# A change to a kernel

A Trainium2 kernel in Tile. Each change is traced through the code before it is run; then its result is given, and at the end why.

## The inputs

From the reference program:

~~~python
D_MODEL = 1024
BATCH = 1
SEQ = 128
DEPTH = 1
DEC_BATCH = 1
DEC_SEQ = 1024
PAST_LEN = 256
GRID_W = 64
EPS = 1e-6
A_HEADS = 4
A_HEAD_DIM = 128
A_WIDTH = A_HEADS * A_HEAD_DIM
CHUNK = 128
MLA_HEADS = 4
QK_NOPE = 128
QK_ROPE = 64
V_HEAD = 128
B_WIDTH = MLA_HEADS * V_HEAD
Q_RANK = 256
KV_RANK = 128
AXIS_PAIRS = QK_ROPE // 4
ROPE_THETA = 10000.0
Q_BLOCK = 128
ATTN_SCALE = 1.0 / math.sqrt(QK_NOPE + QK_ROPE)
IN_WIDTHS = (A_WIDTH, A_WIDTH, A_WIDTH, Q_RANK, KV_RANK, QK_ROPE, B_WIDTH)
IN_WIDTH = 3 * A_WIDTH + Q_RANK + KV_RANK + QK_ROPE + B_WIDTH
MIX_WIDTH = A_WIDTH + B_WIDTH
kernel_name = 'hymba_chunkmlp_mla_diffusion_step'
_drawn_inputs = setup_inputs
def setup_inputs(seed: int = 0) -> dict:
    key = jax.random.key(seed)
    ks = jax.random.split(key, 20)
    def nrm(k, shape, scale=1.0):
        return jax.random.normal(k, shape, jnp.float32) * scale
    return {
        'x_prompt': nrm(ks[0], (BATCH, SEQ, D_MODEL)),
        'x_sample': nrm(ks[1], (DEC_BATCH, DEC_SEQ, D_MODEL)),
        'cache_ckv': nrm(ks[2], (DEC_BATCH, DEPTH, PAST_LEN, KV_RANK)),
        'cache_krope': nrm(ks[3], (DEC_BATCH, DEPTH, PAST_LEN, QK_ROPE)),
        'c': nrm(ks[4], (DEC_BATCH, D_MODEL)),
        'c_ctx': nrm(ks[5], (D_MODEL,)),
        'norm_g': 1.0 + nrm(ks[6], (DEPTH, D_MODEL), 0.02),
        'w_ada': nrm(ks[7], (DEPTH, D_MODEL, 3 * D_MODEL), D_MODEL ** -0.5),
        'b_ada': nrm(ks[8], (DEPTH, 3 * D_MODEL), 0.01),
        'w_in': nrm(ks[9], (DEPTH, D_MODEL, IN_WIDTH), D_MODEL ** -0.5),
        'w_s': nrm(ks[10], (DEPTH, A_HEADS, CHUNK, CHUNK), CHUNK ** -0.5),
        'b_s': nrm(ks[11], (DEPTH, A_HEADS, CHUNK), 0.02),
        'g_v': 1.0 + nrm(ks[12], (DEPTH, A_HEADS, A_HEAD_DIM), 0.02),
        'q_norm_g': 1.0 + nrm(ks[13], (DEPTH, Q_RANK), 0.02),
        'w_uq': nrm(ks[14], (DEPTH, Q_RANK, MLA_HEADS * (QK_NOPE + QK_ROPE)), Q_RANK ** -0.5),
        'kv_norm_g': 1.0 + nrm(ks[15], (DEPTH, KV_RANK), 0.02),
        'w_ukv': nrm(ks[16], (DEPTH, KV_RANK, MLA_HEADS * (QK_NOPE + V_HEAD)), KV_RANK ** -0.5),
        'w_o': nrm(ks[17], (DEPTH, MIX_WIDTH, D_MODEL), MIX_WIDTH ** -0.5),
        'final_g': 1.0 + nrm(ks[18], (D_MODEL,), 0.02),
    }
def setup_inputs(seed=0):
    import zlib
    import numpy as np
    out = dict(_drawn_inputs(seed))
    spreads = {}
    factors = {'cache_ckv': 7.759,
     'cache_krope': 8.0,
     'norm_g': 3.154,
     'b_ada': 5.478,
     'b_s': 65.832,
     'g_v': 73.047,
     'q_norm_g': 23.493,
     'kv_norm_g': 22.283,
     'final_g': 23.186}
    for name, (base, spread) in spreads.items():
        noise = np.random.default_rng([zlib.crc32(name.encode()), seed]).standard_normal(out[name].shape)
        drawn = base * np.exp(spread * noise) if base else spread * noise
        out[name] = __import__('jax').numpy.asarray(drawn.astype(out[name].dtype))
    for name, factor in factors.items():
        out[name] = (out[name] * factor).astype(out[name].dtype)
    return out
~~~

## The kernel

This version passes the check below. Parts that the changes do not touch are left out, as marked.

~~~python
import math
from contextlib import ExitStack
import concourse.bass as bass
import concourse.tile as tile
from concourse import mybir
from concourse.masks import make_identity
from concourse._compat import with_exitstack
F32 = mybir.dt.float32
F32R = mybir.dt.float32r
BF16 = mybir.dt.bfloat16
I32 = mybir.dt.int32
AF = mybir.ActivationFunctionType
# ... lines 13 to 15 left out
P = 128
# ... lines 17 to 43 left out
class Plan:
    def __init__(self):
        self.steps, self.made, self.free, self.resources = [], {}, {}, {}
    def add(self, key, eng, cost, fn, deps=(), prio=5.0, takes=(), gives=(), lag=0.1):
        self.steps.append((prio, len(self.steps), key, eng, cost, fn, tuple(deps), takes, gives, lag))
    def run(self):
# ... lines 50 to 53 left out
        while left:
# ... lines 55 to 58 left out
            for s in left:
                _, _, key, engs, cost, fn, deps, takes, gives, lag = s
                when = [(max(self.free[e.upper()], now) + (cost[n] if len(engs) > 1 else cost), n) for n, e in enumerate(engs)]
                eng = engs[min(when)[1]]
                if self.free[eng.upper()] > now + 1e-6 or any(self.made.get(d, 1e9) > now + 1e-6 for d in deps):
# ... lines 64 to 68 left out
                if len(engs) > 1:
                    cost = cost[engs.index(eng)]
                    fn(self.engines[eng.upper()])
                else:
                    fn()
                other = {"v": "G", "G": "V"}.get(eng)
                if other and now < self.shares[other] - 1e-6:
                    r = self.shares[other] - now
                    slow, fast = (0.36, 0.67) if eng == "v" else (0.67, 0.36)
# ... lines 78 to 85 left out
                eng = eng.upper()
                if other:
                    self.shares[eng] = now + cost
                self.free[eng] = now + cost
# ... lines 90 to 93 left out
                self.log.append((now, cost, eng, key))
# ... lines 95 to 104 left out
def tile_hymba_step(ctx: ExitStack, tc: tile.TileContext, I, O):
    nc = tc.nc
    V, S, G, T = nc.vector, nc.scalar, nc.gpsimd, nc.tensor
    def opened(name, bufs=1, space=None, side=None):
        kw = dict(name=name, bufs=bufs, reuse_waits="tile")
# ... lines 110 to 118 left out
        V.tensor_tensor(lo, src, f32(hi), op=ALU.subtract)
# ... lines 120 to 138 left out
    def rsqrt(pool, v, n, tag):
        r, ops = rsqrt_ops(pool, v, n, tag)
        for op in ops:
            op()
        return r
    def rsqrt_paced(pool, ssq, n, width, tag, then):
        v = pool.tile([P, n], F32, tag=f"{tag}v", name=f"{tag}v")
        r, ops = rsqrt_ops(pool, v, n, tag)
        later(0.0, lambda: V.tensor_scalar(v, ssq, 1.0 / width, EPS, op0=ALU.mult, op1=ALU.add))
# ... lines 148 to 150 left out
    def mean_eps(pool, ssq, n, width, tag):
        v = pool.tile([P, n], F32, tag=f"{tag}v", name=f"{tag}v")
        V.tensor_scalar(v, ssq, 1.0 / width, EPS, op0=ALU.mult, op1=ALU.add)
        return v
# ... lines 155 to 161 left out
    waiting = []
    def later(dt, fn):
        waiting.append((now[0] + dt, fn))
        waiting.sort(key=lambda w: w[0])
    def catch_up(until):
        at_ = now[0]
# ... lines 168 to 171 left out
        now[0] = at_
# ... lines 173 to 185 left out
    def need(*keys):
        at_ = now[0]
# ... lines 188 to 191 left out
        now[0] = at_
# ... lines 193 to 213 left out
    c_sm, sm = opened("sm", bufs=2, side="right")
    c_pt, pst = opened("pst", bufs=2, space=PSUM)
    c_pa, psa = opened("psa", bufs=6, space=PSUM)
# ... lines 217 to 229 left out
    at = pc.tile([P, 8, 2, 2], F32, tag="at", name="at")
# ... lines 231 to 239 left out
    c_va, va = opened("va", side="left")
    c_vb, vb = opened("vb", side="left")
# ... lines 242 to 247 left out
    def slot(i, name, shape, dt=F32):
        return (va if i in ("D0", "D1") else vb).tile([P] + shape, dt, tag=i, name=name)
# ... lines 250 to 254 left out
        a, c0 = areas[t // 4, k // 4], (t % 4) * P
        return a[:, k % 4, 0, c0 : c0 + P], a[:, k % 4, 1, c0 : c0 + P]
    def h_cols(k, c0, c1):
# ... lines 258 to 260 left out
        c0, c1 = c0 % 512, (c1 - 1) % 512 + 1
        return a[:, k % 4, 0, c0:c1], a[:, k % 4, 1, c0:c1]
# ... lines 263 to 267 left out
    def load_x(t, i):
        xt[t] = slot(f"X{i}", f"x{t}", [1024])
        nc.sync.dma_start(xt[t], I["x"][t])
    def load_x_aside(t):
        c0 = 2 * P * t - 9 * P
        xt[t] = mixA[:, :, c0 : c0 + 256]
        nc.sync.dma_start(xt[t], I["x"][t].rearrange("p (h c) -> p h c", h=4))
    def x_block(t, k):
        if len(xt[t].shape) == 3:
# ... lines 277 to 279 left out
        both = w1.tile([P, 2, n], F32R, tag=f"w{k}", name=f"{pre}{k}")
        h_, l_ = both[:, 0, :], both[:, 1, :]
        pool_copy(h_, raw)
        G.tensor_tensor(l_, raw, f32(h_), op=ALU.subtract)
        return h_, l_
    def matvec(acc, chunk, cond, k0=0):
        for i, rows in enumerate(chunk):
            kk = k0 + i
            sc = cs[:, cond, kk : kk + 1]
            if kk == 0:
                V.tensor_scalar(acc, rows, sc, None, op0=ALU.mult)
            else:
                V.scalar_tensor_tensor(acc, rows, sc, acc, op0=ALU.mult, op1=ALU.add)
    def load_ada(k):
        out = []
        both = slot(f"D{k % 3}", f"ada{k}", [8, 256])
        for hf_ in range(2):
            nc.sync.dma_start(both[:, 4 * hf_ : 4 * hf_ + 4, :], I["ada_ss"][k][:, hf_ * 4 : hf_ * 4 + 4, :])
        return [both[:, i, :] for i in range(8)]
    mps, rowsb = {}, {}
    def mod_rows(k):
        mps[k] = psa.tile([P, 512], F32, tag="acc", name=f"mod{k}")
        for i in range(2):
            for j in range(4):
                kk = 4 * i + j
                T.matmul(mps[k][32 * j : 32 * j + 32, 0:256], csp[:, kk, :], ada[k][kk], start=i == 0, stop=i == 1)
    def mod_copy(k, e=None):
        rowsb[k] = vb.tile([P, 256], F32, tag="acc", name=f"rows{k}", bufs=2)
        if e is S:
            S.copy(rowsb[k], mps[k][:, 0:256])
        else:
            V.tensor_copy(rowsb[k], mps[k][:, 0:256])
    def mod_cols(k):
        for c in range(2):
            T.matmul(mps[k][:, 256 + 2 * c : 258 + 2 * c], rowsb[k][:, c * P : (c + 1) * P], sel, start=True, stop=True)
    def mod_act(k):
        S.activation(at[:, k, :, 0], mps[k][:, 256:258], AF.Identity, bias=badaT[:, k, 0:1])
        S.activation(at[:, k, :, 1], mps[k][:, 258:260], AF.Identity, bias=gbias[:, k : k + 1], scale=normg[:, k : k + 1])
    def transposes(k, ts_, ps):
        for j, t in enumerate(ts_):
            T.transpose(ps[:, j * P : (j + 1) * P], x_block(t, k), ident)
    turns = [0]
    def modulate(k, c0, c1, ps, cond, hf=None, low=None):
        w = c1 - c0
        if hf is None:
            hf = w1.tile([P, 512], F32, tag=f"hf{turns[0] % 3}", name=f"hf{k}{c0}")
            turns[0] += 1
        hi, lo = h_cols(k, c0, c1)
        S.activation(hi, ps, AF.Identity, bias=at[:, k, cond, 0:1], scale=at[:, k, cond, 1:2])
        S.activation(hf[:, :w], ps, AF.Identity, bias=at[:, k, cond, 0:1], scale=at[:, k, cond, 1:2])
        if low is None:
            lo_of(lo, hf[:, :w], hi)
        else:
            low.append(lambda: lo_of(lo, hf[:, :w], hi))
    def v_terms(k, t, acc):
        a, b = h_of(k, t)
        T.matmul(acc, a, wvh[k], start=k == 0, stop=False)
        T.matmul(acc, a, wvl[k], start=False, stop=False)
        T.matmul(acc, b, wvh[k], start=False, stop=k == NK - 1)
    ada = {}
    def load_k(k):
        if k < NK:
            ada[k] = load_ada(k)
            load_wv(k)
    kvg = mc.tile([P, P], F32, tag="kvg", name="kvg")
    vacc = {}
    xps = {}
    def square(eng, t, out):
        junk = vb.tile([P, 1024], BF16, tag="junk" if eng is S else "junkV", name=f"junk{t}")
        if len(xt[t].shape) == 3:
            junk = junk.rearrange("p (h c) -> p h c", h=4)
        if eng is S:
            S.activation(junk, xt[t], AF.Square, accum_out=out)
        else:
            V.scalar_tensor_tensor(junk, xt[t], 1.0, xt[t], op0=ALU.mult, op1=ALU.mult, accum_out=out)
    def scale_x(eng, t, r):
        if eng is S:
            S.activation(xt[t], xt[t], AF.Copy, scale=r)
        elif eng is G:
            G.tensor_scalar(xt[t], xt[t], r, 0.0, op0=ALU.mult, op1=ALU.add)
# ... lines 360 to 367 stand in the diff
        V.tensor_scalar(w, v, -0.5, None, op0=ALU.mult)
        for _ in range(3):
            V.tensor_tensor(t, w, r, op=ALU.mult)
            V.tensor_tensor(t, t, r, op=ALU.mult)
            V.scalar_tensor_tensor(r, t, 1.5, r, op0=ALU.add, op1=ALU.mult)
        return r
    def first_stats(ts_, engs):
        ssq = vb.tile([P, 3], F32, tag="ssq", name=f"ssq{ts_[0]}", bufs=2)
        for j, t in enumerate(ts_):
# ... lines 377 to 387 stand in the diff
            v_terms(k, t, vacc[t])
    engines = {mybir.EngineType.PE, mybir.EngineType.Activation, mybir.EngineType.DVE, mybir.EngineType.Pool}
    with tc.manual_schedule(engines=engines):
        warm = psa.tile([P, 512], F32, tag="acc", name="warm")
        def keep_warm(n):
            for _ in range(n):
                T.matmul(warm[:, 0:P], ident, ones, start=True, stop=True)
        def modulation(k):
            mod_rows(k)
            mod_copy(k)
            mod_cols(k)
            mod_act(k)
        keep_warm(22)
# ... lines 401 to 410 stand in the diff
        mod_rows(0)
        mod_copy(0, S)
        for j, eng in enumerate((S, V, V)):
            scale_x(eng, j, r0[:, j : j + 1])
        wvh[0], wvl[0] = split_w1(0, wvr[0], 512, "v")
        mod_cols(0)
        mod_act(0)
        h_pe(0, 2)
        ssq1 = vb.tile([P, 3], F32, tag="ssq", name="ssq3", bufs=2)
# ... lines 420 to 427 stand in the diff
        mod_copy(1, S)
        mod_cols(1)
# ... lines 430 to 436 stand in the diff
        h_ev(0, 3)
        load_k(3)
        h_pe(1, 3)
        v_block(1, (0, 1, 2))
        wvh[2], wvl[2] = split_w1(2, wvr[2], 512, "v")
# ... lines 442 to 447 stand in the diff
        for k in range(2, NK):
            load_k(k + 2)
# ... lines 450 to 457 stand in the diff
                mod_rows(k + 1)
            v_block(k - 1, (2, 3) if k > 2 else (4,))
            h_ev(k, 0)
# ... lines 461 to 467 stand in the diff
                mod_act(k + 1)
            if k == 3:
                for t in (6, 7, 8):
                    load_x_aside(t)
            if k == 5:
                ssq2 = vb.tile([P, 3], F32, tag="ssq", name="ssq6", bufs=2)
# ... lines 474 to 482 stand in the diff
    c_mb, mb = opened("mb", side="right")
    mixB = mb.tile([P, 4, NT * P], F32, tag="mixB", name="mixB")
    c_zr, zr = opened("zr", side="right")
    zraw = zr.tile([P, NT, 448], F32, tag="zraw", name="zraw")
    ssz = zr.tile([P, NT, 2], F32, tag="ssz", name="ssz")
    wsT = vc.tile([P, 4, P], F32, tag="wsT", name="wsT")
    bsb = vc.tile([P, 4, P], F32, tag="bsb", name="bsb")
    nc.sync.dma_start(wsT, I["wsT"])
    nc.sync.dma_start(bsb, I["b_s"].broadcast_to([P, 512]))
    nc.sync.dma_start(kvg, I["kv_g"].broadcast_to([P, P]))
    plan = Plan()
    plan.engines = {"V": V, "G": G, "S": S}
    step = plan.add
    MP = 3, 3, 3, 3
    MQ = 1.2, 1.2, 0.5, 0.5
    VG, COST = "vG", (0.72, 1.25)
    VG2, COST2, HIGH2 = "v", 1.25, (1.05, 1.3)
    LOWL = 0.4
    SG, HIGH = "SG", (0.62, 0.75)
    def rounded(e, out, in_):
        S.copy(out, in_) if e is S else pool_copy(out, in_)
    places, larges = [f"{n}{i}" for n in ("wr", "hf") for i in range(3)] + ["hx0"], []
    held = {}
    def place_for(key, name, shape, dt=F32):
        held[key] = larges.pop(0) if math.prod(shape) > 512 else places.pop(0)
        return w1.tile([P] + shape, dt, tag=held[key], name=name)
    def leave(*keys):
        for key in keys:
            (larges if held[key] in LARGE else places).append(held.pop(key))
    def exchange(key, deps, takes, gives, n=0):
        step(key, "X", 0.0, lambda: [places.append(larges.pop(0)) for _ in range(n)], deps, 0, takes=takes, gives=gives)
    def bank(pool, tag, name):
        return pool.tile([P, 512], F32, tag=tag, name=name)
    def rsqrt_steps(key, pool, ssq, n, width, tag, prio, deps):
        cell = {}
        def begin():
            v = pool.tile([P, n], F32, tag=f"{tag}v", name=f"{tag}v")
            V.tensor_scalar(v, ssq(), 1.0 / width, EPS, op0=ALU.mult, op1=ALU.add)
            cell["r"], cell["ops"] = rsqrt_ops(pool, v, n, tag)
        count = 3 + (2 if n == 1 else 3) * 3
        step(f"{key}.-1", "V", 0.18, begin, deps, prio)
        for i in range(count):
            step(f"{key}.{i}" if i < count - 1 else key, "V", 0.2, lambda i=i: cell["ops"][i](), [f"{key}.{i - 1}"], prio, lag=0.05)
        return cell
    def load_step(key, fn, deps, prio, cost, takes=()):
        step(key, "D", cost, fn, deps, prio, takes=takes, lag=2.2)
    def post_steps(ts_):
        n, t0 = len(ts_), ts_[0]
        def gelu(t):
            if t == t0:
                ssv[t0] = vc.tile([P, 3, 4], F32, tag="ssv", name=f"ssv{t}", bufs=2)
            gv[t] = vc.tile([P, 4, P], F32, tag="gv", name=f"gv{t}", bufs=3)
            S.activation(gv[t], vacc[t].rearrange("p (h d) -> p h d", h=4), AF.Gelu_apprx_tanh)
        def squares(t, j):
            junk = vc.tile([P, 512], BF16, tag="junk", name=f"junkv{t}")
            for h in range(4):
                S.activation(junk[:, h * P : (h + 1) * P], gv[t][:, h, :], AF.Square, accum_out=ssv[t0][:, j, h : h + 1])
        for j, t in enumerate(ts_):
            step(f"gelu{t}", "S", 0.6, lambda t=t: gelu(t), [f"v{t}"], 1, takes=("gv",), gives=("psa",), lag=0.15)
            step(f"sq{t}", "S", 1.95, lambda t=t, j=j: squares(t, j), [f"gelu{t}", *([f"gelu{t0}"] if j else [])], 1.5)
        cell = rsqrt_steps(f"rv{t0}", vc, lambda: ssv[t0][:, :n, :].rearrange("p t h -> p (t h)"), 4 * n, float(P), f"vv{n}", 0, [f"sq{t}" for t in ts_])
        def divide(j, t, eng):
            rb = cell["r"][:, 4 * j : 4 * j + 4].unsqueeze(2).broadcast_to([P, 4, P])
            eng.tensor_tensor(gv[t], gv[t], rb, op=ALU.mult)
        def mix(t):
            mps[t] = bank(pst, "t", f"mixp{t}")
            for h in range(4):
                T.matmul(mps[t][:, h * P : (h + 1) * P], gv[t][:, h, :], wsT[:, h, :], start=True, stop=True)
        def mix_out(t):
            for h in range(4):
                V.scalar_tensor_tensor(
                    mixA[:, h, t * P : (t + 1) * P], mps[t][:, h * P : (h + 1) * P], gvT[:, h : h + 1], bsb[:, h, :],
                    op0=ALU.mult, op1=ALU.add,
                )
        for j, t in enumerate(ts_):
            step(f"gv{t}", "v", 0.72, lambda t=t, j=j: divide(j, t, V), [f"rv{t0}"], 0.5)
            step(f"mp{t}", "T", 0.87, lambda t=t: mix(t), [f"gv{t}"], MIXP, takes=("pst",), gives=("gv",))
            step(f"mix{t}", "V", 1.4, lambda t=t: mix_out(t), [f"mp{t}", *(["xT7"] if t > 2 else [])], 1, gives=("pst",))
    hps = {}
    def h_steps(k, prio):
        low, cell = [], {}
        def pe():
            hps[k] = bank(pst, "t", f"h2{k}")
            transposes(k, (6, 7, 8), hps[k])
        def part(c0, c1, cond):
            hf = place_for(("hf", k, cond), f"hf2{k}{cond}", [512])
            modulate(k, c0, c1, hps[k][:, c0 - 6 * P : c1 - 6 * P], cond, hf, low)
# ... lines 570 to 577 left out
    def v_steps(k, t, prio):
        def pe():
            if k == 0:
                vacc[t] = bank(psa, "acc", f"vacc{t}")
            v_terms(k, t, vacc[t])
# ... lines 583 to 613 left out
    def z_steps(t, prio):
        def pe(k):
            if k == 0:
                zps[t] = bank(psa, "acc", f"zacc{t}")
# ... lines 618 to 622 left out
        def squares():
            j1 = sm.tile([P, 256], BF16, tag="j1", name=f"j1{t}", bufs=1)
# ... lines 625 to 635 left out
    def gate_steps(j):
# ... lines 637 to 640 left out
        def pe(i):
            if i == 0:
                cell["ps"] = bank(pst, "t", f"gps{j}")
# ... lines 644 to 652 left out
        before = [f"go{j - 1}"] if j else []
# ... lines 654 to 679 left out
        before = [order["load"] + "!"] if order["load"] else [f"wq{NK - 1}"]
# ... lines 681 to 725 left out
        before = [order["high"] + "!"] if order["high"] else []
# ... lines 727 to 733 left out
    def product_steps(ph, j, prio, deps):
        q = j // 2
        def pe(k):
            key = CHAIN[ph], j
            if ph in FIRST and k == 0:
                chain[key] = bank(psa, "acc", f"pr{ph}{j}")
# ... lines 740 to 785 left out
            step(f"u6{j}", "V", 0.72, lambda: V.tensor_tensor(uu[j], uu[j], bk(), op=ALU.add), [m], 1, gives=("psa",))
# ... lines 787 to 800 left out
            step(f"c7{j}", "V", 0.72, lambda: V.tensor_tensor(ww[j], ww[j], bk(), op=ALU.add), [m, f"c3{j}"], 1)
# ... lines 802 to 805 left out
            step(f"c4{j}", "V", 0.72, lambda: V.tensor_tensor(uu[j], uu[j], bk(), op=ALU.add), [m, f"u6{j}"], 1, gives=("psa",))
# ... lines 807 to 845 left out
    def prompt_part(ph, q, prio):
        c, y = PART[ph]
        def pe(k):
            if y == 0 and k == 0:
                pps[q, c] = bank(pst, "t", f"pps{q}{c}")
# ... lines 851 to 856 left out
    def prompt_ends(q, c):
# ... lines 858 to 860 left out
        def tr():
            pps[q, c] = bank(pst, "t", f"poT{q}{c}")
# ... lines 863 to 911 left out
    def fold_steps(i):
# ... lines 913 to 916 left out
        def pe():
            cell["ps"] = ps = bank(pst, "t", f"fold{i}")
# ... lines 919 to 963 left out
    def cq_steps(t0, n):
        cell = {}
        cols = slice(t0 * P, (t0 + n) * P)
        def pe():
            cell["ps"] = ps = bank(pst, "t", f"cqT{t0}")
# ... lines 969 to 976 left out
    def pieces(c0, c1):
        out = []
        for x, (a, b) in enumerate(((0, 512), (512, 1024), (1024, 1152))):
            lo, hi = max(a, c0), min(b, c1)
# ... lines 981 to 983 left out
    def qn_steps(c0, c1, h, prio, deps):
        cell = {}
        gc = slice(c0, c1)
        def pe():
            cell["ps"] = ps = bank(psa, "acc", f"qn{c0}{h}")
            passes3(ps[:, : c1 - c0], [(zq["wfh"][:, q, h, :], zq["wfl"][:, q, h, :], zq["cqh"][:, q, gc], zq["cql"][:, q, gc]) for q in range(2)])
        def dst(x, a, b, i):
            return sixteen[:, 4 * i + h, a:b] if x == 2 else eight["n", x][:, 4 * i + h, a:b]
        n = pieces(c0, c1)
        cost = 0.11 + 0.5 * (c1 - c0) / 512
        key = f"qn{c0}{h}"
        step(f"{key}p", "T", 6 * (0.013 + (c1 - c0) / 2400), pe, [f"fo{h // 2}1", *(f"cq{t}" for t in range(c0 // P, c1 // P, 2)), *deps], prio, takes=("psa",))
        step(f"{key}h", "S", cost + 0.1 * len(n), lambda: [S.copy(dst(x, a, b, 0), cell["ps"][:, p0:p1]) for p0, p1, x, a, b in n], [f"{key}p"], 1.5)
        step(key, "V", cost + 0.2 * len(n), lambda: [lo_of(dst(x, a, b, 1), cell["ps"][:, p0:p1], dst(x, a, b, 0)) for p0, p1, x, a, b in n], [f"{key}h"], 1.5, gives=("psa",))
    def qnp_steps(prio, deps):
        cell = {}
        def pe():
            cell["ps"] = ps = bank(psa, "acc", "qnp")
# ... lines 1002 to 1007 left out
    def qr_steps(t0, n, prio, deps):
# ... lines 1009 to 1013 left out
        def pe():
            cell["ps"] = ps = bank(psa, "acc", f"qr{t0}")
# ... lines 1016 to 1025 left out
        def turn():
            cell["r1"] = there(t0 - 4) if kept else place_for(("r1", t0), f"r1{t0}", [n, 4, 64])
            V.tensor_tensor(cell["r1"], heads4(), table(0), op=ALU.mult)
        def cross(e, i):
            if i == 0:
                cell["r2"] = place_for(("r2", t0), f"r2{t0}", [n, 4, 64])
            a, b = (slice(0, 32), slice(32, 64))[:: 1 if i == 0 else -1]
            e.tensor_tensor(cell["r2"][..., a], cell["un"][..., b], table(1)[..., a], op=ALU.mult)
        def add(e):
            e.tensor_tensor(cell["r1"], cell["r1"], cell["r2"], op=ALU.add)
            leave(("r2", t0))
        def tr(x):
            srcs = [cell["un"]] if last else [cell["r1"], cell["un"]]
            cell[x] = tp = bank(psa, "acc", f"qrT{t0 + x}")
# ... lines 1040 to 1043 left out
            if x == n - 1 and not kept:
                leave(("r1", t0))
# ... lines 1046 to 1060 left out
        if not last:
            step(f"{key}t", "V", 0.2 + 0.25 * n, turn, [f"{key}p", f"{key}c", "rt", *([f"qr{t0 - 4}T{n - 1}"] if kept else [])], QRV, takes=() if kept else ("slot",), gives=("psa",))
            step(f"{key}x", VG, half, lambda e: cross(e, 0), [f"{key}c", "rt"], QRV, takes=("r2", "slot"))
            step(f"{key}y", VG, half, lambda e: cross(e, 1), [f"{key}x!"], QRV)
            step(f"{key}z", VG, (0.2 + 0.25 * n, 0.25 + 0.45 * n), add, [f"{key}x", f"{key}y", f"{key}t"], QRV - 0.1, gives=("r2", "slot"))
# ... lines 1066 to 1071 left out
                step(f"{key}o{x}{par}", "V", 0.72, lambda x=x, par=par: V.tensor_tensor(dst(x, par, 1), src(x, par), f32(dst(x, par, 0)), op=ALU.subtract), [f"{key}h{x}{par}"], QRV,
                     gives=("psa",) if par else ())
# ... lines 1074 to 1083 left out
    def ropek_steps(t0, n):
        cell = {}
        ts_ = slice(t0, t0 + n)
        def kr(c0, c1):
            return zraw[:, ts_, 384 + c0 : 384 + c1]
        def first():
            cell["b"] = place_for(("kb", t0), f"kb{t0}", [n, 64])
            V.tensor_tensor(cell["b"][:, :, 0:32], kr(32, 64), rk[1][:, ts_, 0:32], op=ALU.mult)
            V.tensor_tensor(cell["b"][:, :, 32:64], kr(0, 32), rk[1][:, ts_, 32:64], op=ALU.mult)
        def second():
            V.tensor_tensor(kr(0, 64), kr(0, 64), rk[0][:, ts_, :], op=ALU.mult)
# ... lines 1095 to 1104 left out
    def key_steps(t0, n, kind, prio):
        cell = {}
        sl = slice(t0 * P, (t0 + n) * P)
        def pe():
            cell["ps"] = ps = bank(psa, "acc", f"kT{t0}{kind}")
# ... lines 1110 to 1161 left out
    with tc.manual_schedule(engines=engines):
        plan.resources.update(psa=1, pst=2, slot=7, large=0, tmp=0, po=0, gv=3, ga=1, raw=2, wop=2, r2=1)
# ... lines 1164 to 1171 left out
        for ts_ in ([0, 1, 2], [3, 4, 5], [6, 7], [8]):
            post_steps(ts_)
# ... lines 1174 to 1232 left out
        warm_e = sm.tile([P, 1], F32, tag="warm", name="warm_e", bufs=1)
# ... lines 1234 to 1243 left out
    c_po, pso = opened("pso", bufs=1, space=PSUM)
    c_ps, pss = opened("pss", bufs=2, space=PSUM)
# ... lines 1246 to 1248 left out
    def room_for_parts(t, name):
# ... lines 1250 to 1257 left out
        if i < 3:
            b = ap_.tile([P, 512], F32R, tag=f"pl{i}", name=f"pl{name}", bufs=1)
        return a, b
    es = {}
    s2 = pss.tile([P, 2, 256], F32, tag="s2", name="s2", bufs=1)
    def softmax(t, h, lat_, con_):
        m = sm.tile([P, 2], F32, tag="m", name=f"m{t}{h}", bufs=3)
        nb = sm.tile([P, 1], F32, tag="nb", name=f"nb{t}{h}", bufs=3)
        su = sm.tile([P, 2], F32, tag="su", name=f"su{t}{h}", bufs=3)
        rs = sm.tile([P, 1], F32, tag="rs", name=f"rs{t}{h}", bufs=3)
        e = ap_.tile([P, 1280], F32, tag="e", name=f"e{t}{h}", bufs=8)
# ... lines 1269 to 1295 left out
    def score_steps(t, h):
# ... lines 1297 to 1299 left out
        def lat(half):
            if half == 0:
                cell["s"] = pss.tile([P, 2, 512], F32, tag="s1", name=f"s1{t}{h}", bufs=2)
# ... lines 1303 to 1311 left out
    def value_steps(t):
# ... lines 1313 to 1340 left out
        def fin1():
            cell["os"] = ap_.tile([P, 512], F32, tag="os", name=f"os{t}", bufs=1)
# ... lines 1343 to 1355 left out
    def flats(a):
        cols = a.rearrange("p k s c -> p (k s c)")
        return [cols[:, n * 1024 : (n + 1) * 1024] for n in range(cols.shape[1] // 1024)]
# ... lines 1359 to 1380 left out
    def next_load():
# ... lines 1382 to 1384 left out
        if k < 4:
            raw_free[0] = False
            r = wo.tile([P, 1024], F32, tag="wor", name=f"wor{k}", bufs=1)
        else:
            r = ap_.tile([P, 1280], F32, tag="e", name=f"wor{k}", bufs=8)[:, :1024]
# ... lines 1390 to 1413 left out
    def own_steps():
# ... lines 1415 to 1423 left out
        def shift():
            e = cell["e"] = ex.tile([P, 512], F32, tag="e8", name="e8")
            m = sm.tile([P, 4], F32, tag="m8", name="m8", bufs=1)
            nb = cell["nb"] = sm.tile([P, 4], F32, tag="nb8", name="nb8", bufs=1)
            su = cell["su"] = sm.tile([P, 4], F32, tag="su8", name="su8", bufs=1)
# ... lines 1429 to 1434 left out
        def divide():
            rs = sm.tile([P, 4], F32, tag="rs8", name="rs8", bufs=1)
# ... lines 1437 to 1451 left out
        def av():
# ... lines 1453 to 1457 left out
            cell["os"] = ap_.tile([P, 512], F32, tag="os", name="os8", bufs=1)
# ... lines 1459 to 1496 left out
    with tc.manual_schedule(engines=engines):
        mh, ml, xr, wps = {}, {}, {}, {}
        tail = []
        def mix_tiles(t):
            mh[t] = flat_p[len(mh) % 2].rearrange("p (c q) -> p c q", c=8)
            ml[t] = wo.tile([P, 8, P], F32R, tag="ml", name=f"ml{t}", bufs=2)
# ... lines 1503 to 1511 left out
        def out_terms(t, ps, c0, c1, ks):
            for k in ks:
                wo_need(k)
                a, b = mh[t][:, k, :], ml[t][:, k, :]
                T.matmul(ps, a, woh[k][:, c0:c1], start=k == 0, stop=False)
                T.matmul(ps, a, wol[k][:, c0:c1], start=False, stop=False)
                T.matmul(ps, b, woh[k][:, c0:c1], start=False, stop=k == NK - 1)
# ... lines 1519 to 1538 left out
        c_pw, psw = opened("psw", bufs=5, space=PSUM)
# ... lines 1540 to 1544 left out
        def load_xr(t):
            xr[t] = ep.tile([P, 1024], F32, tag="xr", name=f"xr{t}", bufs=4)
            nc.sync.dma_start(xr[t], I["x"][t])
# ... lines 1548 to 1564 left out
    def finish(t, parts):
        y = ep.tile([P, 1024], F32, tag="y", name=f"y{t}", bufs=2)
# ... lines 1567 to 1569 left out
        for j, (ps, c0, c1) in enumerate(parts):
            V.tensor_tensor(y[:, c0:c1], ps, gt[:, c0:c1], op=ALU.mult)
            V.tensor_tensor(y[:, c0:c1], y[:, c0:c1], xr[t][:, c0:c1], op=ALU.add)
            S.activation(xr[t][:, c0:c1], y[:, c0:c1], AF.Square, accum_out=ss[:, j : j + 1])
        s1 = sm.tile([P, 1], F32, tag="fs1", name=f"fs1{t}")
        V.tensor_reduce(s1, ss[:, :n], axis=AX.X, op=ALU.add)
        v = mean_eps(sm, s1, 1, 1024.0, "f")
        r = rsqrt(sm, v, 1, "f")
        V.scalar_tensor_tensor(y, y, r, fg, op0=ALU.mult, op1=ALU.mult)
        nc.sync.dma_start(O["y"][t], y)
    def finish_last(t, parts):
        y = ep.tile([P, 1024], F32, tag="y", name=f"y{t}", bufs=2)
        z = ep.tile([P, 1024], F32, tag="xr", name=f"z{t}", bufs=4)
        gt = gate[0].rearrange("p j r -> p (j r)")
        ss = sm.tile([P, 4], F32, tag="fss", name=f"fss{t}")
        junk = sm.tile([P, 256], BF16, tag="j1", name="jf", bufs=1)
# ... lines 1586 to 1588 left out
        for j, (ps, c0, c1) in enumerate(parts):
            V.tensor_tensor(y[:, c0:c1], ps, gt[:, c0:c1], op=ALU.mult)
            V.tensor_tensor(y[:, c0:c1], y[:, c0:c1], xr[t][:, c0:c1], op=ALU.add)
            if j < n - 1:
                S.activation(xr[t][:, c0:c1], y[:, c0:c1], AF.Square, accum_out=ss[:, j : j + 1])
            else:
                V.scalar_tensor_tensor(junk[:, : c1 - c0], y[:, c0:c1], 1.0, y[:, c0:c1], op0=ALU.mult, op1=ALU.mult, accum_out=ss[:, j : j + 1])
            G.tensor_tensor(z[:, c0:c1], y[:, c0:c1], fg[:, c0:c1], op=ALU.mult)
# ... lines 1597 to 1605 left out
        V.scalar_tensor_tensor(u, r, r, v, op0=ALU.mult, op1=ALU.mult)
        V.tensor_scalar(u, u, -0.5, 1.5, op0=ALU.mult, op1=ALU.add)
        V.tensor_scalar(r, r, u, None, op0=ALU.mult)
# ... lines 1609 to 1620 left out
    for n, t in enumerate(worder):
# ... lines 1622 to 1627 left out
        for i, (c0, c1) in enumerate(LASTP if last else ((0, 512), (512, 1024))):
            ps = psw.tile([P, 512], F32, tag="w", name=f"w{t}{i}")[:, : c1 - c0]
            out_terms(t, ps, c0, c1, range(NK))
            parts.append((ps, c0, c1))
# ... lines 1632 to 1697 left out
def kernel(**inputs):
# ... lines 1699 to 1702 left out
    I = {k: nc.dram_tensor(f"in_{k}", v.shape, mybir.dt.from_np(v.dtype), kind="ExternalInput").ap() for k, v in lay.items()}
# ... lines 1704 to 1714 left out
~~~

## The check

Each version is built for the chip and then run in the instruction-level simulator with its race detector on. The run must end, and the outputs must be finite and agree with the reference within bounds. A version can fail by a data race, a semaphore race, a deadlock, NaN or inf, wrong values, a read of memory that it has not written, or a refusal by the build. The simulator fills memory that was never written with NaN and refuses most reads of bytes that still belong to an earlier tile. Tile gives a tile its slot at its first write; tiles of one tag take their slots in the order in which the code first writes them, while other ready work may be reordered; a deadlock over slots is found when the kernel is built.

## Change 1, to the kernel above

~~~diff
--- before.py
+++ after.py
@@ -360,8 +360,9 @@
         else:
             V.tensor_scalar(xt[t], xt[t], r, None, op0=ALU.mult)
     def roots(ssq, bank, name):
-        v, t, w = (bank[:, 4 * i : 4 * i + 3] for i in range(3))
-        r = vb.tile([P, 3], F32, tag="x3p", name=f"r{name}", bufs=2)
+        n = ssq.shape[1]
+        v, t, w = (bank[:, 4 * i : 4 * i + n] for i in range(3))
+        r = vb.tile([P, n], F32, tag=f"xr{name}", name=f"xr{name}")
         V.tensor_scalar(v, ssq, 1.0 / 1024.0, EPS, op0=ALU.mult, op1=ALU.add)
         V.tensor_scalar(t.bitcast(I32), v.bitcast(I32), 1, None, op0=ALU.logical_shift_right)
         V.tensor_scalar(r.bitcast(I32), t.bitcast(I32), -1, 0x5F3759DF, op0=ALU.mult, op1=ALU.add)
@@ -377,11 +378,11 @@
             square(engs[j], t, ssq[:, j : j + 1])
         return roots(ssq, vacc[4], "0")
     def h_pe(k, n):
-        ts_ = ((0, 1, 2, 3), (4, 5), (0, 1, 2), (3, 4, 5))[n]
+        ts_ = ((0, 1, 2, 3), (4, 5), (0, 1, 2), (3, 4), (5,))[n]
         xps[k, n] = pst.tile([P, 512], F32, tag="t", name=f"xT{k}{n}")
         transposes(k, ts_, xps[k, n])
     def h_ev(k, n):
-        for c0, c1, at_ in (((0, 512, 0),), ((512, 768, 0),), ((0, 384, 0),), ((384, 512, 0), (512, 768, P)))[n]:
+        for c0, c1, at_ in (((0, 512, 0),), ((512, 768, 0),), ((0, 384, 0),), ((384, 512, 0), (512, 640, P)), ((640, 768, 0),))[n]:
             modulate(k, c0, c1, xps[k, n][:, at_ : at_ + c1 - c0], 0)
     def v_block(k, ts_):
         for t in ts_:
@@ -401,10 +402,11 @@
         for t in (0, 1, 2):
             load_x(t, t)
         load_k(0)
-        for t in (3, 4, 5):
+        for t in (3, 4):
             load_x(t, t)
         load_k(1)
         load_k(2)
+        load_x(5, 5)
         for t in range(5):
             vacc[t] = psa.tile([P, 512], F32, tag="acc", name=f"vacc{t}")
         r0 = first_stats([0, 1, 2], (S, V, S))
@@ -420,8 +422,7 @@
         square(V, 3, ssq1[:, 0:1])
         h_ev(0, 2)
         square(S, 4, ssq1[:, 1:2])
-        square(V, 5, ssq1[:, 2:3])
-        r1 = roots(ssq1, vacc[3], "1")
+        r1 = roots(ssq1[:, 0:2], vacc[3], "1")
         keep_warm(W1)
         v_block(0, (0, 1, 2))
         mod_rows(1)
@@ -430,7 +431,7 @@
         mod_act(1)
         h_pe(1, 2)
         wvh[1], wvl[1] = split_w1(1, wvr[1], 512, "v")
-        for j in range(3):
+        for j in range(2):
             scale_x(V, 3 + j, r1[:, j : j + 1])
         h_ev(1, 2)
         h_pe(0, 3)
@@ -442,6 +443,7 @@
         mod_rows(2)
         mod_copy(2)
         h_ev(1, 3)
+        square(V, 5, ssq1[:, 2:3])
         v_block(0, (3, 4))
         mod_cols(2)
         mod_act(2)
@@ -450,8 +452,8 @@
             more = k + 1 < NK
             h_pe(k, 0)
             v_block(k - 1, (0,) if k > 2 else (3,))
-            h_pe(k, 1)
             if k > 2:
+                h_pe(k, 1)
                 v_block(k - 1, (1,))
             if more:
                 wvh[k + 1], wvl[k + 1] = split_w1(k + 1, wvr[k + 1], 512, "v")
@@ -461,7 +463,17 @@
             if more:
                 mod_copy(k + 1)
                 mod_cols(k + 1)
-            h_ev(k, 1)
+            if k == 2:
+                r2 = roots(ssq1[:, 2:3], mps[2][:, 384:512], "2")
+                scale_x(V, 5, r2[:, 0:1])
+                h_pe(0, 4)
+                h_pe(2, 1)
+                h_ev(0, 4)
+                h_pe(1, 4)
+                h_ev(2, 1)
+                h_ev(1, 4)
+            else:
+                h_ev(k, 1)
             if k > 2:
                 v_block(k - 1, (4,))
             if more:
@@ -474,9 +486,9 @@
                 for j, eng in enumerate((S, V, V)):
                     square(eng, 6 + j, ssq2[:, j : j + 1])
             if k == 6:
-                r2 = rsqrt(vb, mean_eps(vb, ssq2, 3, 1024.0, "x3"), 3, "x3")
+                r3 = rsqrt(vb, mean_eps(vb, ssq2, 3, 1024.0, "x3"), 3, "x3")
                 for j, eng in enumerate((G, G, V)):
-                    scale_x(eng, 6 + j, r2[:, j : j + 1])
+                    scale_x(eng, 6 + j, r3[:, j : j + 1])
     gv, ssv = {}, {}
     closed(c_vb)
     c_vc, vc = opened("vc", side="left")
~~~

### Trace

1. The diff, hunk by hunk.
- `roots`: width `n = ssq.shape[1]`; scratch `v, t, w` sliced from a PSUM bank at columns 0, 4 and 8; result `r` is `[P, n]` under tag `xr{name}`, one buffer, instead of the two-buffer `x3p`.
- `h_pe`/`h_ev`: index 3 shrinks to x tiles 3 and 4 (columns 384:512 and 512:640); a new index 4 covers tile 5 (columns 640:768). Pool `pst`, tag `t`.
- Loads: `load_x(5, 5)` moves behind `load_k(2)`.
- First stats: tile 5 leaves `ssq1`'s early fill; `r1` uses `ssq1[:, 0:2]` and `vacc[3]`.
- `scale_x` covers tiles 3 and 4 only.
- `square(V, 5, ssq1[:, 2:3])` follows `h_ev(1, 3)`.
- Loop: `h_pe(k, 1)` is conditional on `k > 2`.
- Loop, k == 2: `roots(ssq1[:, 2:3], mps[2][:, 384:512], "2")`, `scale_x`, then transposes and evictions for (0,4), (2,1) and (1,4).
- k == 6: rename of `r2` to `r3`.

2. Shapes in `roots`. For n = 3, 2 and 1 the slices are 0:n, 4:4+n and 8:8+n, inside 512 columns or inside the 128-column slice. `V.tensor_tensor(t, w, r, ...)` has one PSUM input (`w`) and one SBUF input (`r`); the second product has `t` in PSUM and `r` in SBUF. The Trainium skill's PSUM page allows at most one PSUM tensor input per VectorE instruction, and that holds. All PSUM writes are 4-byte dtypes. The operands are legal.

3. Does `r` keep its bytes long enough? The tags are `xr0`, `xr1` and `xr2`, each made once, so no later tile takes their place inside the pool. Growth is a few small tiles.

4. Columns of h. Old index 3 wrote 384:768 from tiles 3, 4 and 5. The new one writes 384:512 from bank columns 0:128, and 512:640 from `at_ = P`, columns 128:256; these are the transposes j = 0 and j = 1. Index 4 writes 640:768 from columns 0:128, where tile 5 is j = 0. In `h_cols`, 640:768 becomes 128:256 after the mod, within its 512 area. For k = 2, index 1 still covers tiles 4 and 5, columns 512:768. Every column of k = 0 and k = 1 is written once.

5. Is tile 5's late h read too early? `v_block` runs over tiles 0 to 4 only: `v_block(0, (3, 4))`, `v_block(1, (3,))`, `v_block(1, (4,))`. Those read columns up to 640, so the tile 5 columns have no reader in this section.

6. Is x5 scaled before its transposes? `load_x(5, 5)` precedes `square(V, 5, ...)`, then `roots`, then `scale_x(V, 5, r2[:, 0:1])`, then `h_pe(0, 4)`, `h_pe(2, 1)`, `h_pe(1, 4)`. `h_pe(2, 0)` ahead of them touches tiles 0 to 3 only. The statistic in column 2 of `ssq1` is written before `roots` reads it.

7. The two `pst` slots at k = 2. `h_pe(2, 0)` takes one, `h_pe(0, 4)` the other. `h_pe(2, 1)` needs the release after `h_ev(2, 0)`, which is earlier in the code. `h_pe(1, 4)` needs `h_ev(0, 4)`, also placed ahead of it. No cycle here.

8. The psa banks at k = 2. `psa` has `bufs=6`, tag `acc`. `vacc[0]` to `vacc[4]` are five tiles, all written by k = 0's `v_block` calls and accumulating until `stop=k == NK - 1`, so all five hold slots throughout the loop. `plan.resources.update(psa=1, ...)` later agrees: one slot is left. That sixth slot passes between `mps[k]` tiles. `warm` is either released by now or takes yet another slot, which could only tighten the count.

9. What does the passing code need for `mps[3]`? `mod_rows(3)` writes it first, so the slot must come from `mps[2]`. There the last accessor of `mps[2]` is `mod_act(2)`, called before the loop, so the slot frees in time.

10. What does the new code do to `mps[2]`? The k = 2 order in the code is:
- PE: `mod_rows(k + 1)`, first write of `mps[3]`;
- V: `mod_copy(k + 1)`; with `e` absent this takes the branch `V.tensor_copy(rowsb[k], mps[k][:, 0:256])`, reading `mps[3]`;
- PE: `mod_cols(3)`;
- V: `roots(ssq1[:, 2:3], mps[2][:, 384:512], "2")`, writing and reading `mps[2]`.

A tile is released only after all its accessors, so `mps[2]` is now held until the last `roots` instruction that uses it.

11. Follow the waits. The first matmul of `mod_rows(3)` needs a free `acc` slot: five belong to `vacc`, the sixth to `mps[2]`. It therefore waits on `roots` on VectorE. `roots` stands behind `mod_copy(3)` on VectorE, and `mod_copy(3)` waits for `mod_rows(3)`. PE waits on V's later instruction while V's earlier instruction waits on PE: a closed cycle.

12. Could another order break it? The block is `tc.manual_schedule(engines=engines)` with DVE and PE in the set, so the written order of those engines is taken as binding; VectorE's queue is also strict FIFO by the Trainium skill's TensorE page. If V work could move, `roots` might pass `mod_copy(3)`, since it needs only `ssq1` and `mps[2]`. Manual scheduling speaks against that. Could a `vacc` slot free up? No: their last terms and the gelu reads come far later.

13. Might `mps[3]` take the bytes of `mps[2]` anyway, with columns 384:512 being otherwise unused? Slots are whole tiles, and a release depends on every accessor, so the tile is not given away early. Stale scratch is not what happens first.

14. Remaining places. `ssq` has two buffers: `ssq6` at k = 5 takes the oldest, `ssq0`, long since read. `hf` rotates over three tags, and each new `modulate` has its low part issued at once. The rename to `r3` is consistent in both uses.

15. Weighing. Shapes, columns, statistics and `pst` slots hold. The extended life of `mps[2]` past the first write of `mps[3]`, with six `acc` slots all taken, forms a certain cycle between PE and VectorE under the written order. The forecast is a deadlock over slots, found when the kernel is built.

Verdict before the run: it deadlocks (chance of passing: 5 in 100).

### Result

The version deadlocked.

~~~text
DeadlockException: Deadlock detected!
Tile mod3_363 (needed by I-364, InstMatmult from kernel.py::305) is waiting for a slot of tag 'acc' of pool 'psa' (bufs=6); all of that tag's slots are held by mod2_316, vacc0_170, vacc1_171, vacc2_172, vacc3_173, vacc4_174.
Tile ada6_476 (needed by I-477, InstDMACopy from kernel.py::297) is waiting for a slot of tag 'D0' of pool 'va' (bufs=1); all of that tag's slots are held by ada3_296.
If the tiles on a line above must be live at the same time, raise bufs= for their tag or give some of them another tag.
  line 1717, in kernel: with tile.TileContext(nc) as tc, tc.manual_schedule(engines=_ORDERED):
~~~

## Trying a fix

Steps 10 and 11 found it: mod3_363, first written by I-364 in `mod_rows(3)`, wants a sixth `acc` slot, but mod2_316 is kept by `roots`, behind `mod_copy(3)` on VectorE. ada3_296 holds `D0` for the same blocked matmuls. Scratch in `mps[3]`, live until `mod_act(3)`, needs no slot.

~~~diff
--- before.py
+++ after.py
@@ -465,5 +465,5 @@
                 mod_cols(k + 1)
             if k == 2:
-                r2 = roots(ssq1[:, 2:3], mps[2][:, 384:512], "2")
+                r2 = roots(ssq1[:, 2:3], mps[3][:, 384:512], "2")
                 scale_x(V, 5, r2[:, 0:1])
                 h_pe(0, 4)
~~~

`mps[2]` again ends at `mod_act(2)`, so `mod_rows(3)` gets its slot. `roots` then waits only for earlier work, and `mod_act(3)` already keeps `mps[3]` beyond it. Rows fill columns 0:256 and `mod_cols` 256:260, so the scratch at 384:395 overlaps neither. The `acc` count stays six and the two `pst` slots close no cycle. What remains is a hidden fault in SBUF space or in left-out lines, which weighs little. Chance of passing: 88 in 100.

The patched version passed the check.

The run confirms that the slot cycle is gone and that no second fault stood behind it in the check; it was not run on a chip. The patch cures the fault and keeps the whole change. `roots` now also waits for `mod_cols(3)`, which writes the same bank. The try gave the scratch as 384:395, which is the span for a width of 3. Here `ssq1[:, 2:3]` has a width of 1, so the scratch is columns 384, 388 and 392, within 384:393; it still overlaps neither the rows nor the columns of `mod_cols`. Another place to mend is the position of the `roots` call, likely ahead of `mod_rows(k + 1)` at k = 2; that was not run.

## Why change 1 failed

A tile keeps its slot until its last access, and `manual_schedule` keeps the written engine order. The first rule is Tile's; the second agrees with the deadlock, but no printed line states it. Before the change these lines were safe because the last printed access to `mps[2]` was `mod_act(2)`, and the calls of `roots` on `vacc[4]` and `vacc[3]` add no access after a bank's former last one.

On a chip. The build stops while the instructions are being ordered, so no program exists and nothing reaches a chip.

The trace in hindsight. Steps 8 to 11 decided it, and they hold. The message lists six holders and `warm` is not among them, which settles step 8's doubt. Step 12 took the written order of PE and VectorE as binding without a printed definition of `manual_schedule`; the deadlock agrees with that. The wait of `ada6` for `D0` was not foreseen; it was gone once the first wait was cured. The patched version keeps the column split, the late load of tile 5 and the `pst` order that steps 4 to 7 examined, and it passed in the simulator.

To carry over. When a change adds an access to a tile after that tile's former last use, count the slots of its tag. If a later tile of the tag needs that slot, check whether the added access waits, through data or through a fixed engine order, for the later tile's first write.
